# A change to a kernel

A Trainium2 kernel in raw Bass. Each change is traced through the code before it is run; then its result is given, and at the end why.

## The inputs

From the reference program:

~~~python
D_MODEL = 1024
BATCH = 1
SEQ = 256
DEPTH = 4
DEC_BATCH = 1
DEC_SEQ = 32
PAST_LEN = 512
CHUNK = 64
N_MIXERS = 3
N_POOL_LAYERS = (DEPTH + 2) // 3
N_ATTN_LAYERS = (DEPTH + 1) // 3
N_RWKV_LAYERS = DEPTH // 3
D_FF = 4 * D_MODEL
RMS_EPS = 1e-6
POOL_WINDOWS = (2, 4, 8, 16)
POOL_GROUPS = 4
POOL_GW = D_MODEL // POOL_GROUPS
POOL_HIST = max(POOL_WINDOWS) - 1
ATTN_HEADS = 8
ATTN_HEAD_DIM = D_MODEL // ATTN_HEADS
IDX_HEADS = 8
IDX_DIM = 64
TOPK_MAX = 256
ROPE_THETA = 500000.0
ROPE_FRACTION = 4
Q_BLOCK = 128
NEG_INF = -1e30
Q_W = ATTN_HEADS * ATTN_HEAD_DIM
OFF_K = Q_W
OFF_V = OFF_K + ATTN_HEAD_DIM
OFF_QI = OFF_V + ATTN_HEAD_DIM
OFF_KI = OFF_QI + IDX_HEADS * IDX_DIM
OFF_WI = OFF_KI + IDX_DIM
ATTN_IN_W = OFF_WI + IDX_HEADS
RWKV_HEAD = 64
RWKV_HEADS = D_MODEL // RWKV_HEAD
DECAY_LORA = 64
AAA_LORA = 64
GATE_LORA = 128
LNX_EPS = 64e-5
kernel_name = 'hybrid_pool_dsa_rwkv7_stream_step'
~~~

The reference program's inputs, by name, type and shape:

~~~text
x_prompt: float32 [1, 256, 1024]
x_sample: float32 [1, 32, 1024]
state_pool: float32 [2, 1, 15, 1024]
cache_k: float32 [1, 1, 512, 128]
cache_v: float32 [1, 1, 512, 128]
cache_kidx: float32 [1, 1, 512, 64]
state_shift: float32 [1, 1, 1, 1024]
state_wkv: float32 [1, 1, 16, 64, 64]
ln1_g: float32 [4, 1024]
ln2_g: float32 [4, 1024]
w_up: float32 [4, 1024, 4096]
w_down: float32 [4, 4096, 1024]
ln_f_g: float32 [1024]
pool_w: float32 [2, 4, 256, 256]
pool_scale: float32 [2, 1024]
attn_w_in: float32 [1, 1024, 1864]
attn_w_out: float32 [1, 1024, 1024]
rwkv_mix: float32 [1, 6, 1024]
rwkv_w0: float32 [1, 1024]
rwkv_w1: float32 [1, 1024, 64]
rwkv_w2: float32 [1, 64, 1024]
rwkv_a0: float32 [1, 1024]
rwkv_a1: float32 [1, 1024, 64]
rwkv_a2: float32 [1, 64, 1024]
rwkv_g1: float32 [1, 1024, 128]
rwkv_g2: float32 [1, 128, 1024]
rwkv_k_k: float32 [1, 1024]
rwkv_k_a: float32 [1, 1024]
rwkv_r_k: float32 [1, 16, 64]
rwkv_w_r: float32 [1, 1024, 1024]
rwkv_w_k: float32 [1, 1024, 1024]
rwkv_w_v: float32 [1, 1024, 1024]
rwkv_w_o: float32 [1, 1024, 1024]
rwkv_lnx_g: float32 [1, 1024]
rwkv_lnx_b: float32 [1, 1024]
~~~

## The kernel

This version passes the check below. Parts that the changes do not touch are left out, as marked.

~~~python
import concourse.bass as bass
from concourse import mybir
import numpy as np
F32, F32R = mybir.dt.float32, mybir.dt.float32r
ALU, ACT, AX = mybir.AluOpType, mybir.ActivationFunctionType, mybir.AxisListType
P = 128
D = 1024
C = D // P
SEQ, DEC = 256, 32
T = SEQ + DEC
PAST = 512
DEPTH = 4
FF = 4 * D
KT = 4
CW = 512
RAWS, SPLITS = 4, 2
# ... lines 17 to 29 left out
THETA = 500000.0
N = 64
CH = 32
NCH = T // CH
HEADS16 = D // N
KW = N + CH
# ... lines 36 to 47 left out
def shape_constants():
    pos = np.concatenate([np.arange(SEQ), PAST + np.arange(DEC)]).astype(np.float32)
    parts = {}
# ... lines 51 to 54 left out
    def rope(dim, block):
        half = dim // 4 // 2
        inv = np.float32(THETA) ** (-np.arange(half, dtype=np.float32) / np.float32(half))
# ... lines 58 to 68 left out
    parts["cos_i"], parts["sin_i"], parts["swap_i"] = rope(DI, DI)
    count = np.arange(HIST) + 1.0
# ... lines 71 to 77 stand in the diff
    parts["from_head"] = np.zeros((P, D))
    parts["from_head"][0:D // N] = to_head.transpose(1, 0, 2).reshape(D // N, D)
# ... lines 80 to 83 left out
    order, at = {}, 0
    for k, v in parts.items():
        order[k] = (at, v.shape[1])
        at += v.shape[1]
    return np.concatenate([v for v in parts.values()], axis=1).astype(np.float32), order
class Signal:
    def __init__(self, nc, name):
        self.sem, self.base = nc.alloc_semaphore(name), 0
    def at(self, k):
        return self.base + k
# ... lines 94 to 97 left out
        self.sem, self.n = nc.alloc_semaphore(name), 0
    def step(self, eng, ins):
        self.n += 1
        ins.then_inc(self.sem, 1)
        eng.wait_ge(self.sem, self.n)
def build(nc, A, O, const_order):
# ... lines 104 to 107 left out
    hi_at = raw_at + RAWS * KT * CW * 4
    lo_at = hi_at + SPLITS * KT * CW * 4
    work = lo_at + SPLITS * KT * CW * 4
    def at(name, offset, shape, dt=F32):
        return nc.alloc_sbuf_tensor_at(name, shape, dt, offset=offset)
    def unit(k):
        return work + k * UNIT
# ... lines 115 to 117 left out
        def take(self, name, shape, dt=F32):
            size = int(np.prod(shape[1:])) * 4
            t = at(name, self.next, shape, dt)
            self.next += (size + 31) // 32 * 32
            return t
# ... lines 123 to 128 left out
    ident, ones, head_ones = (fixed[:, k * P:(k + 1) * P] for k in range(3))
# ... lines 130 to 137 left out
    PS = nc.alloc_psum_tensor("PS", [P, 8, 512], F32)
# ... lines 139 to 141 left out
    consts = A["shape_constants"]
    def const_dram(name, rows=P):
        o, w = const_order[name]
        return consts[0:rows, o:o + w]
# ... lines 146 to 149 left out
    S = {n: Signal(nc, n) for n in (
# ... lines 151 to 153 left out
        "max_ready", "exp_ready", "prob_ready", "turned", "turned_out", "value_ready", "value_out", "taken",
        "repeated", "residual", "added", "pre_hi", "pre_lo", "lerp_ready", "in_hi",
# ... lines 156 to 162 stand in the diff
        return w[r0:r0 + KT * P, c0:c0 + width].rearrange("(k p) n -> p k n", p=P)
    chunks = []
# ... lines 165 to 167 left out
        for c0 in range(0, cols, CW):
# ... lines 169 to 215 left out
    def make_lo(dve, n, repeat=0, early=False):
        if n in split_early["lo"] or n >= len(chunks):
            return
        if early:
            split_early["lo"].add(n)
        width = chunks[n][1]
        dve.wait_ge(hi_made, n + 1)
        if repeat:
            nc.vector.tensor_tensor(w_lo[:, n % SPLITS, :, width:width + repeat],
                                    raw[:, n % RAWS, :, width - repeat:width],
                                    w_hi[:, n % SPLITS, :, width:width + repeat].bitcast(F32), ALU.subtract)
        nc.vector.tensor_tensor(w_lo[:, n % SPLITS, :, 0:width], raw[:, n % RAWS, :, 0:width],
                                w_hi[:, n % SPLITS, :, 0:width].bitcast(F32), ALU.subtract).then_inc(lo_made, 1)
    def use_chunk(slot, rhs_hi, rhs_lo, bank, first, last, width=CW, midway=None):
# ... lines 230 to 258 left out
    def norm_pe(pe, sq, bank=7):
# ... lines 260 to 263 left out
    def norm_dve(dve, gain, row, outs, bank=7):
# ... lines 265 to 282 left out
    after = dict(zip(STAGES, STAGES[1:]))
# ... lines 284 to 355 left out
        make_hi(act, end, early=True)
# ... lines 357 to 364 left out
        make_lo(dve, end, early=True)
# ... lines 366 to 374 left out
        load, pe_s, dve_s = S["stage_load"], S["stage_pe"], S["stage_dve"]
# ... lines 376 to 396 left out
                            .then_inc(S["load2"].sem, 16)
# ... lines 398 to 407 left out
                pe.wait_ge(S["load2"].sem, S["load2"].at(16 * (len(VEC_SOURCES) + 1)))
# ... lines 409 to 547 left out
    def project_residual(stage, key, src=None, halves=None, before=None, ready=None):
        a = first_chunk[key]
        act_s, dve_s = S["act2"], S["dve2"]
        with nc.Block() as block:
# ... lines 552 to 557 stand in the diff
                    before["act"](act)
                for k in () if halves else (0, KT):
# ... lines 560 to 592 left out
        squares_s, sum_s, inv_s, root_s, h_s, turned, tok_act, tok_dve, store = (S[n] for n in (
            "squares", "sum_ready", "var_ready", "rstd_ready", "h_ready", "turned", "act2", "dve2", "store"))
        parts = ((0, 2, P), (2, 3, DEC))
# ... lines 596 to 663 left out
        load, pe_s, dve_s, act_s, pool_s = (S[k] for k in ("stage_load", "stage_pe", "stage_dve", "stage_act",
                                                           "stage_pool"))
        in_hi, in_lo = S["in_hi"], S["in_lo"]
# ... lines 667 to 758 left out
                    sp.dma_start(O[2 + g][j, 0], rows[0:HIST, g, :]).then_inc(S["store"].sem, 16)
                sp.wait_ge(S["store"].sem, S["store"].at(32))
# ... lines 761 to 817 left out
        load, pe_s, dve_s, act_s, pool_s = (S[k] for k in ("stage_load", "stage_pe", "stage_dve", "stage_act",
                                                           "stage_pool"))
# ... lines 820 to 964 left out
                        .then_inc(S["store"].sem, 16)
                    sp.dma_start(O[5 + 2 * k][0, 0], tok[0:DEC, 2, :]).then_inc(S["store"].sem, 16)
# ... lines 967 to 1181 left out
                sp.wait_ge(S["store"].sem, S["store"].at(0))
    def stage_rwkv():
        a0 = first_chunk["rwkv_w_r"]
        load, pe_s, dve_s, act_s, pool_s = (S[k] for k in ("stage_load", "stage_pe", "stage_dve", "stage_act",
                                                           "stage_pool"))
# ... lines 1187 to 1190 left out
        bk = at("bk", unit(4), [P, 2, C, T])
# ... lines 1192 to 1197 left out
        ar = at("ar", unit(12), [P, 2, C, T])
# ... lines 1199 to 1212 left out
        HN = D // N
        to_head = at("to_head", unit(9) + 8192, [P, C, HN])
        g2 = at("gate_w2", hi_at, [P, D])
        inner = at("lora_inner", unit(14), [P, 3, T])
        last_decay = at("last_decay", unit(14) + 3456, [P, C, NCH])
        LAST = (SEQ, HS - 1)
        parts = ((1, 0, SEQ), (SEQ + 2, SEQ, DEC))
        lerp_s, in_hi, in_lo = S["lerp_ready"], S["in_hi"], S["in_lo"]
# ... lines 1221 to 1234 left out
                    sp.dma_start(dst[0:N, :], A[name][0]).then_inc(S["load2"].sem, 16)
                sp.dma_start(scan_keep[:, :], const_dram("scan_keep")).then_inc(S["load2"].sem, 16)
                sp.dma_start(to_head[:, :, :].rearrange("p c n -> p (c n)"), const_dram("to_head")) \
                    .then_inc(S["load2"].sem, 16)
# ... lines 1239 to 1241 left out
                        .then_inc(S["store"].sem, 16)
                load_ahead(sp, a0 + 5, a0 + 12)
                sp.wait_ge(S["store"].sem, S["store"].at(32))
# ... lines 1245 to 1279 left out
                        pe.wait_ge(S["load2"].sem, S["load2"].at(64))
# ... lines 1281 to 1480 left out
                def step(ins):
                    dve_own.step(dve, ins)
# ... lines 1483 to 1514 left out
        GT = 4 * CH
        PSLOTS, SSLOTS = SEQ // GT * HEADS16, HEADS16 // 4
        small_at = unit(14)
        v_tok, a_tok = at("v_tokens", hi_at, [P, PSLOTS, N]), at("a_tokens", hi_at + 8192, [P, PSLOTS, N])
        k_tok = at("k_tokens", hi_at + 16384, [P, PSLOTS, KW])
        b_tok = at("b_tokens", hi_at + 28672, [P, PSLOTS, KW])
        gram = at("gram", hi_at + 40960, [P, 2, PSLOTS, CH])
        inv = at("inverse", hi_at + 49152, [P, CH, CH])
        product = [at(f"product{i}", hi_at + 53248 + 1024 * i, [P, 256]) for i in range(2)]
        tail = Area(hi_at + 55296)
# ... lines 1525 to 1543 stand in the diff
        state_at.update({"s0": unit(7) + 6144, "s1": unit(10) + 16384})
# ... lines 1545 to 1553 stand in the diff
        def group(g):
            return slice(CH * g, CH * g + CH)
        tok_jobs = [(src, dst, g) for src, dst in ((v[:, :, :], v_tok), (ar[:, 0, :, :], a_tok), (t2[:, :, :], k_tok),
                                                   (t1[:, :, :], b_tok)) for g in range(2)]
        with nc.Block() as block:
# ... lines 1559 to 1565 stand in the diff
                sp.wait_ge(load.sem, load.at(48))
            @block.tensor
# ... lines 1568 to 1602 left out
            def _(dve):
# ... lines 1604 to 1610 stand in the diff
        act_s.close(5)
        dve_s.close(5)
        pool_s.close(1)
        (gram_a, gram_bc, gram_smp, masked_a, masked_bc, masked_smp, zeroed, inverted, spread_ak, based, applied, solved_out,
         applied_k, k_solved, carry_pe, carried, adds_pe, adds_out, y_own_out, step_pe, stepped, y_pe, y_out, rows_pe,
         rows_out, out_pe, out_made) = (S[n] for n in (
# ... lines 1617 to 1625 stand in the diff
            def slot(ng, half, c):
                return HEADS16 * ng + C * half + c
            @block.tensor
            def _(pe):
# ... lines 1630 to 1638 left out
                def gram_out(ng):
                    for c in range(C):
                        for g in range(4):
                            t = slice((4 * ng + g) * CH, (4 * ng + g + 1) * CH)
                            for kind in range(2):
                                for half in range(2):
                                    at0 = c * N + kind * CH
# ... lines 1646 to 1648 left out
                    mm.then_inc(gram_bc.sem, 1)
                def gram_sample():
                    t = slice(SEQ, T)
# ... lines 1652 to 1657 stand in the diff
                            f, c, at0 = half_of(h % 2), h // 2, h // 4 * P + N + kind * CH
                            mm = nc.tensor.matmul(PS[group(h % 4), 0, at0:at0 + CH], bk[f, kind, c, t], ar[f, 1, c, t],
                                                  start=True, stop=True)
                    mm.then_inc(gram_smp.sem, 1)
                def apply(diag, rhs, b, sig):
                    for s in range(8 * b, 8 * b + 8):
                        mm = nc.tensor.matmul(PS[:, 2 * b + s % 8 // 4, s % 4 * KW:(s % 4 + 1) * KW], diag[:, s, :],
                                              rhs[:, s, :], start=True, stop=True)
                    mm.then_inc(sig.sem, 1)
                def apply_sample(diag, rhs, bank, sig):
                    for s in range(SSLOTS):
                        mm = nc.tensor.matmul(PS[:, bank, s * KW:(s + 1) * KW], diag[:, s, :], rhs[:, s, :],
                                              start=True, stop=True)
                    mm.then_inc(sig.sem, 1)
                def carries(ng, q):
# ... lines 1673 to 1679 left out
                    mm.then_inc(carry_pe.sem, 1)
                def adds(ng, q):
# ... lines 1682 to 1694 left out
                    mm.then_inc(adds_pe.sem, 1)
                def sample_products(lhs, rhs, bank, at0, width):
                    for h in range(HEADS16):
                        col = at0 + h // 4 * width
# ... lines 1699 to 1743 stand in the diff
                    else:
                        pe.wait_ge(carried.sem, carried.at(i))
                    carries(ng, q)
                    if i:
                        pe.wait_ge(adds_out.sem, adds_out.at(i))
                        pe.wait_ge(y_own_out.sem, y_own_out.at(i))
                    adds(ng, q)
# ... lines 1751 to 1797 stand in the diff
            def _(pool):
                nc.gpsimd.memset(ak_diag[:, :, :], 0.0).then_inc(zeroed.sem, 1)
                nc.gpsimd.memset(x_diag[:, :, :], 0.0).then_inc(zeroed.sem, 1)
            @block.scalar
            def _(act):
                act.wait_ge(zeroed.sem, zeroed.at(1))
                act.wait_ge(masked_a.sem, masked_a.at(2))
                for g in range(4):
                    ins = nc.scalar.activation(ak_diag[group(g), :, group(g)], gram[group(g), 1, :, :], ACT.Copy)
# ... lines 1807 to 1814 stand in the diff
                                         PS[:, 2 * b:2 * b + 2, 0:4 * KW], ACT.Copy).then_inc(solved_out.sem, 1)
                banks = PS[:, 4:8, :]
                for i, (ng, q) in enumerate(quads()):
                    act.wait_ge(adds_pe.sem, adds_pe.at(i + 1))
                    nc.scalar.activation(add[:, 4 * ng:4 * ng + 4, 4 * q:4 * q + 4, :],
                                         banks[:, :, 0:4 * N].rearrange("p g (c n) -> p g c n", n=N), ACT.Copy) \
                        .then_inc(adds_out.sem, 1)
                    nc.scalar.activation(y[:, 4 * q:4 * q + 4, ng * GT:(ng + 1) * GT].rearrange("p c (g t) -> p g c t", t=CH),
# ... lines 1823 to 1835 stand in the diff
                nc.scalar.activation(y[:, :, SEQ:T].rearrange("p (i b) t -> p b i t", b=2),
                                     pair[:, :, 4 * N:4 * KW].rearrange("p b (i t) -> p b i t", t=CH), ACT.Copy) \
                    .then_inc(y_own_out.sem, 1)
                act.wait_ge(y_pe.sem, y_pe.at(2))
                for n in range(w_out, w_out + 2):
                    make_hi(act, n, early=True)
                for g in range(2):
                    act.wait_ge(out_pe.sem, out_pe.at(g + 1))
                    nc.scalar.activation(state_out[0:N, g, :].rearrange("p (b n) -> p b n", b=2),
# ... lines 1845 to 1851 stand in the diff
                sp.dma_start(from_head[0:HN, :, :].rearrange("p c n -> p (c n)"), const_dram("from_head", HN)) \
                    .then_inc(S["load2"].sem, 16)
                for g in range(2):
# ... lines 1855 to 1861 stand in the diff
                def step(ins):
                    dve_own.step(dve, ins)
                def substitute(x, first, end):
                    flat = x[:, :, :]
                    for s in range(first, end):
                        rows, cols = s, CH - 1 - s
                        tmp = product[s % 2][:, 0:rows * cols].rearrange("p (j t) -> p j t", t=cols)
                        step(V.tensor_tensor(tmp, flat[:, 0:s, s:s + 1].to_broadcast([P, rows, cols]),
                                             flat[:, s, s + 1:CH].unsqueeze(1).to_broadcast([P, rows, cols]), ALU.mult))
                        step(V.tensor_tensor(flat[:, 0:s, s + 1:CH], flat[:, 0:s, s + 1:CH], tmp, ALU.add))
                def diagonal(x):
                    step(V.memset(x[:, :, :].rearrange("p s t -> p (s t)")[:, 0:CH * CH:CH + 1], 1.0))
                for ng in range(2):
                    dve.wait_ge(gram_a.sem, gram_a.at(ng + 1))
                    V.tensor_tensor(gram[:, :, HEADS16 * ng:HEADS16 * (ng + 1), :],
                                    PS[:, 2 * ng:2 * ng + 2, :].rearrange("p b (s k n) -> p k (b s) n", k=2, n=CH),
# ... lines 1878 to 1884 stand in the diff
                        V.tensor_tensor(dst[:, HEADS16 * ng:HEADS16 * (ng + 1), N:KW],
                                        PS[:, 4 + 2 * ng:6 + 2 * ng, :].rearrange("p b (s k n) -> p k (b s) n", k=2, n=CH)
# ... lines 1887 to 1995 stand in the diff
            for q in range(2):
# ... lines 1997 to 2005 left out
            pe.wait_ge(S["load2"].sem, S["load2"].at(16))
            for q in range(2):
                for c in range(KT * q, KT * q + KT):
                    mm = nc.tensor.matmul(PS[:, c, 0:T], from_head[0:HN, c, :], var[0:HN, :], start=True, stop=True)
                mm.then_inc(spread_s.sem, 1)
# ... lines 2011 to 2013 left out
            ins.then_inc(S["gain_ready"].sem, 1)
# ... lines 2015 to 2022 left out
        def norm_heads_dve(dve):
# ... lines 2024 to 2033 left out
            V.reciprocal(var[0:HN, :], var[0:HN, :]).then_inc(inv_s_.sem, 1)
            dve.wait_ge(S["gain_ready"].sem, S["gain_ready"].at(1))
# ... lines 2036 to 2038 left out
            for q in range(2):
                dve.wait_ge(spread_s.sem, spread_s.at(q + 1))
                dve_own.step(dve, V.tensor_tensor(y[:, four(q), :], y[:, four(q), :], PS[:, four(q), 0:T], ALU.mult))
                V.tensor_tensor(y[:, four(q), :], y[:, four(q), :], bonus[:, four(q), :], ALU.add).then_inc(mixed_s.sem, 1)
# ... lines 2043 to 2052 stand in the diff
        key = stage.rstrip("0123")
        STAGE[key](*([int(stage[len(key):])] if key in ("mlp", "pool") else []))
# ... lines 2055 to 2066 left out
    constants, order = shape_constants()
# ... lines 2068 to 2077 left out
~~~

## The check

Each version is built for the chip and then run in the instruction-level simulator with its race detector on. The run must end, and the outputs must be finite and agree with the reference within bounds. A version can fail by a data race, a semaphore race, a deadlock, NaN or inf, wrong values, a read of memory that it has not written, or a refusal by the build. The simulator fills memory that was never written with NaN and refuses most reads of bytes that still belong to an earlier tile. The race detector takes semaphore waits and drains, with what follows from them, as order. Queue order serves between TensorE's matmuls and transposes, except in the row-tile case below; on another engine it does not order a compute instruction's write after an earlier compute instruction's read, whatever the distance. It also counts as data races, when nothing orders them, two engines on one PSUM bank and 32-partition quadrant, reads included; two matmuls from different row tiles of one tiling mode into one bank and quadrant; and two Pool instructions in which different Q7 cores both read or both write the same 16 partitions, the cores being counted from each operand's start partition. A wait on an engine's compute instruction covers its earlier compute instructions. Most reads of SBUF or PSUM bytes last written under another tensor's name are refused, padding included.

## Change 1, to the kernel above

~~~diff
--- before.py
+++ after.py
@@ -71,7 +71,7 @@
     parts["inv_count"] = np.broadcast_to(1.0 / count, (P, HIST))
     parts["scan_keep"] = np.broadcast_to((np.arange(T) % CH != 0) * 1.0, (P, T))
     t, s = np.arange(P)[:, None] % CH, np.arange(CH)[None, :]
-    parts["chunk_masks"] = np.concatenate([(s < t) * 1.0, (t <= s) * 1.0], axis=1)
+    parts["chunk_masks"] = np.concatenate([(s < t) * 1.0, (t <= s) * 1.0, (t < s) * 1.0], axis=1)
     parts["pair_eye"] = (np.arange(P)[:, None] % N == np.arange(N)[None, :]) * 1.0
     to_head = np.arange(D // N)[None, :, None] == 2 * np.arange(C)[:, None, None] + head_of[None, None, :]
     parts["to_head"] = to_head.transpose(2, 0, 1).reshape(P, D // N * C) * 1.0
@@ -156,7 +156,8 @@
         "in_lo", "y_copied", "mean_ready", "centred", "centred_sq", "spread_ready", "spread_inv", "root_ready",
         "mixed_ready", "gram_a", "gram_bc", "gram_smp", "masked_a", "masked_bc", "masked_smp", "zeroed", "inverted",
         "spread_ak", "based", "applied", "solved_out", "applied_k", "k_solved", "carry_pe", "carried", "adds_pe",
-        "adds_out", "y_own_out", "step_pe", "stepped", "y_pe", "y_out", "rows_pe", "rows_out", "out_pe", "out_made", "gain_ready",
+        "adds_out", "y_own_out", "step_pe", "stepped", "y_pe", "y_out", "rows_pe", "rows_out", "out_pe", "out_made", "gain_ready", "spread_x",
+        "power_pe", "power_out", "double_pe", "double_out", "deviation",
         "inner_done", "inner_out", "lora_done", "lora_out", "proj_out")}
     dve_own, act_own, pool_own = Own(nc, "dve_own"), Own(nc, "act_own"), Own(nc, "pool_own")
     def rows4(w, r0, c0, width=CW):
@@ -552,6 +553,8 @@
             @block.sync
             def _(sp):
                 load_ahead(sp, a, a + 4)
+                if before:
+                    before["sp"](sp)
             @block.scalar
             def _(act):
                 if before:
@@ -1525,19 +1528,17 @@
         va_s = tail.take("va_sample", [P, 2, SSLOTS, N])
         bk_s = tail.take("bk_sample", [P, 2, SSLOTS, KW])
         gram_s = tail.take("gram_sample", [P, 2, SSLOTS, CH])
-        inv_s = tail.take("inverse_sample", [P, CH, CH])
-        x_diag_s = tail.take("x_diag_sample", [P, SSLOTS, P])
+        gram_t = tail.take("gram_turned", [P, SSLOTS, CH])
         ak_diag_s = tail.take("ak_diag_sample", [P, SSLOTS, P])
+        power = [tail.take("power0", [P, 2, SSLOTS, P]), at("power1", unit(12) + 4096, [P, 2, SSLOTS, P])]
         x_diag = at("x_diag", unit(10), [P, PSLOTS, P])
         ak_diag = at("ak_diag", unit(6), [P, PSLOTS, P])
         solved = at("solved", unit(4), [P, PSLOTS, KW])
-        solved_s = at("solved_sample", unit(4) + 12288, [P, SSLOTS, KW])
         state_rows = at("state_rows", unit(4) + 13824, [P, HEADS16, N])
-        inv_back = at("inverse_back", unit(12) + 4096, [P, CH, CH])
         carry = at("carry", hi_at + 28672, [P, 8, C, KW])
-        carry_s = at("carry_sample", hi_at + 55296 + 5120, [P, C, KW])
+        carry_s = at("carry_sample", hi_at + 55296 + 8704, [P, C, KW])
         add = at("add", unit(10), [P, 8, C, N])
-        add_s = at("add_sample", hi_at + 55296 + 5120 + 3072, [P, C, N])
+        add_s = at("add_sample", hi_at + 55296 + 8704 + 3072, [P, C, N])
         y = at("y", unit(6), ARC)
         state_at = {n: unit(12) + 2048 * (n - 2) for n in range(2, 6)}
         state_at.update({n: unit(7) + 2048 * (n - 6) for n in range(6, 9)})
@@ -1545,9 +1546,9 @@
         states = {n: at(f"state_{n}", a, [P, C, N]) for n, a in state_at.items()}
         states[1] = add[:, 0, :, :]
         state_out = at("state_out", unit(4), [P, 2, D])
-        masks = at("masks", small_at, [P, 2, CH])
-        pair_eye = at("pair_eye", small_at + 256, [P, N])
-        to_head = at("to_head_again", small_at + 512, [P, C, HN])
+        masks = at("masks", small_at, [P, 3, CH])
+        pair_eye = at("pair_eye", small_at + 384, [P, N])
+        to_head = at("to_head_again", small_at + 640, [P, C, HN])
         from_head = at("from_head_again", unit(4) + 8192, [P, C, P])
         def half_of(i):
             return slice(N * i, N * i + N)
@@ -1559,7 +1560,7 @@
             @block.sync
             def _(sp):
                 sp.dma_start(masks[:, :, :].rearrange("p a b -> p (a b)"),
-                             consts[:, const_order["chunk_masks"][0]:const_order["chunk_masks"][0] + 2 * CH]) \
+                             const_dram("chunk_masks")) \
                     .then_inc(load.sem, 16)
                 sp.dma_start(pair_eye[:, :], const_dram("pair_eye")).then_inc(load.sem, 16)
                 sp.dma_start(to_head[:, :, :].rearrange("p c n -> p (c n)"), const_dram("to_head")).then_inc(load.sem, 16)
@@ -1604,7 +1605,7 @@
                 copy_out(dve, 1, dve_s)
             @block.gpsimd
             def _(pool):
-                nc.gpsimd.memset(x_diag_s[:, :, :], 0.0)
+                nc.gpsimd.memset(power[0][:, :, :, :], 0.0)
                 nc.gpsimd.memset(ak_diag_s[:, :, :], 0.0).then_inc(pool_s.sem, 1)
         load.close(48)
         pe_s.close(10)
@@ -1617,9 +1618,12 @@
             "gram_a", "gram_bc", "gram_smp", "masked_a", "masked_bc", "masked_smp", "zeroed", "inverted", "spread_ak",
             "based", "applied", "solved_out", "applied_k", "k_solved", "carry_pe", "carried", "adds_pe", "adds_out",
             "y_own_out", "step_pe", "stepped", "y_pe", "y_out", "rows_pe", "rows_out", "out_pe", "out_made"))
+        spread_x, power_pe, power_out, double_pe, double_out = (S[n] for n in (
+            "spread_x", "power_pe", "power_out", "double_pe", "double_out"))
         strict = masks[:, 0, :].unsqueeze(1).unsqueeze(1)
         upto = masks[:, 1, :].unsqueeze(1).unsqueeze(1)
         w_out = first_chunk["rwkv_w_o"]
+        CHAIN = (1, 2, 3, 8, 4, 5, 6, 7)
         with nc.Block() as block:
             def quads():
                 return [(ng, q) for ng in range(2) for q in range(2)]
@@ -1652,6 +1656,10 @@
                     for h in range(HEADS16):
                         f, c, at0 = half_of(h % 2), h // 2, h // 4 * P
                         nc.tensor.matmul(PS[group(h % 4), 0, at0:at0 + N], ar[f, 0, c, t], bk[f, :, c, t],
+                                         start=True, stop=True)
+                    for h in range(HEADS16):
+                        f, c, at0 = half_of(h % 2), h // 2, h // 4 * CH
+                        nc.tensor.matmul(PS[group(h % 4), 1, at0:at0 + CH], bk[f, 0, c, t], ar[f, 0, c, t],
                                          start=True, stop=True)
                     for kind in range(2):
                         for h in range(HEADS16):
@@ -1699,45 +1707,68 @@
                         mm = nc.tensor.matmul(PS[half_of(h % 2), bank + h // 2 % 2, col:col + width],
                                               lhs(group(h % 4), h // 4), rhs(group(h % 4), h // 4), start=True, stop=True)
                     return mm
-                def step(n, bank):
+                def doubling(level):
+                    now = power[level % 2]
+                    if level:
+                        pe.wait_ge(power_out.sem, power_out.at(level))
+                    if level < 4:
+                        for kind in range(2 if level < 3 else 1):
+                            for s in range(SSLOTS):
+                                mm = nc.tensor.matmul(PS[:, 1 + kind, s * P:(s + 1) * P], now[:, 1 - kind, s, :],
+                                                      now[:, kind, s, :], start=True, stop=True)
+                        mm.then_inc(power_pe.sem, 1)
+                    if level:
+                        pe.wait_ge(double_out.sem, double_out.at(level))
+                    for s in range(SSLOTS):
+                        out = PS[:, 3, s * KW:(s + 1) * KW]
+                        nc.tensor.matmul(out, now[:, 0, s, :], bk_s[:, 0, s, :], start=True, stop=False)
+                        mm = nc.tensor.matmul(out, ident, bk_s[:, 0, s, :], start=False, stop=True)
+                    mm.then_inc(double_pe.sem, 1)
+                def step(j):
+                    n = CHAIN[j]
                     for q in range(2):
-                        if n != 8:
-                            if n > 1:
-                                pe.wait_ge(stepped.sem, stepped.at(2 * (n - 2) + q + 1))
+                        if j:
+                            pe.wait_ge(stepped.sem, stepped.at(2 * (j - 1) + q + 1))
                         for c in range(4 * q, 4 * q + 4):
                             for half in range(2):
                                 f = half_of(half)
                                 w = carry[f, n, c, 0:N] if n != 8 else carry_s[f, c, 0:N]
-                                mm = nc.tensor.matmul(PS[f, bank + q, c % 4 * N:(c % 4 + 1) * N], w,
+                                mm = nc.tensor.matmul(PS[f, 4 + q, c % 4 * N:(c % 4 + 1) * N], w,
                                                       (states[n] if n != 8 else states["s0"])[f, c, :],
                                                       start=True, stop=True)
                         mm.then_inc(step_pe.sem, 1)
-                def outputs(n):
+                def outputs(j):
+                    n = CHAIN[j]
                     for c in range(C):
                         for half in range(2):
                             f = half_of(half)
                             w = carry[f, n, c, N:KW] if n != 8 else carry_s[f, c, N:KW]
-                            at0 = n % 2 * 256 + c * CH
-                            mm = nc.tensor.matmul(PS[f, n // 2, at0:at0 + CH],
+                            bank, at0 = (n // 2, n % 2 * 256 + c * CH) if n != 8 else (6, c * CH)
+                            mm = nc.tensor.matmul(PS[f, bank, at0:at0 + CH],
                                                   (states[n] if n != 8 else states["s0"])[f, c, :], w,
                                                   start=True, stop=True)
                     if n % 2 or n == 8:
                         mm.then_inc(y_pe.sem, 1)
                 gram_pair(0)
                 gram_pair(1)
+                pe.wait_ge(masked_a.sem, masked_a.at(1))
+                gram_sample()
                 gram_out(0)
                 gram_out(1)
-                pe.wait_ge(masked_a.sem, masked_a.at(1))
-                gram_sample()
+                pe.wait_ge(masked_smp.sem, masked_smp.at(1))
+                pe.wait_ge(spread_ak.sem, spread_ak.at(2))
+                for level in range(5):
+                    doubling(level)
                 pe.wait_ge(inverted.sem, inverted.at(1))
-                for b in range(4):
-                    if b == 0:
-                        pe.wait_ge(masked_smp.sem, masked_smp.at(1))
-                    apply(x_diag, b_tok, b, applied)
-                pe.wait_ge(spread_ak.sem, spread_ak.at(1))
+                pe.wait_ge(spread_x.sem, spread_x.at(1))
+                pe.wait_ge(double_out.sem, double_out.at(5))
+                apply(x_diag, b_tok, 0, applied)
+                apply(x_diag, b_tok, 1, applied)
                 for b in range(4):
                     pe.wait_ge(solved_out.sem, solved_out.at(b + 1))
                     apply(ak_diag, solved, b, applied_k)
+                    if b < 2:
+                        apply(x_diag, b_tok, b + 2, applied)
                 for i, (ng, q) in enumerate(quads()):
                     if i == 0:
                         pe.wait_ge(k_solved.sem, k_solved.at(4))
@@ -1751,47 +1782,38 @@
                 pe.wait_ge(carried.sem, carried.at(4))
                 pe.wait_ge(adds_out.sem, adds_out.at(4))
                 pe.wait_ge(y_own_out.sem, y_own_out.at(4))
+                pe.wait_ge(load.sem, load.at(16))
                 for c in range(C):
-                    if c == 0:
-                        pe.wait_ge(load.sem, load.at(16))
-                    mm = nc.tensor.transpose(PS[:, 3, c * N:(c + 1) * N],
+                    mm = nc.tensor.transpose(PS[:, 6, c * N:(c + 1) * N],
                                              state_rows[0:N, 2 * c:2 * c + 2, :].rearrange("v h k -> v (h k)"),
                                              ident[0:N, 0:N])
                 mm.then_inc(rows_pe.sem, 1)
-                pe.wait_ge(inverted.sem, inverted.at(2))
-                apply_sample(x_diag_s, bk_s[:, 0, :, :], 7, applied)
+                apply_sample(ak_diag_s, bk_s[:, 0, :, :], 7, applied_k)
+                step(0)
+                outputs(0)
+                pe.wait_ge(k_solved.sem, k_solved.at(5))
                 pe.wait_ge(rows_out.sem, rows_out.at(1))
-                step(1, 5)
+                sample_products(lambda g, s: va_s[g, 1, s, :], lambda g, s: bk_s[g, 0, s, :], 6, 0, KW) \
+                    .then_inc(carry_pe.sem, 1)
+                step(1)
                 outputs(1)
-                pe.wait_ge(spread_ak.sem, spread_ak.at(2))
-                pe.wait_ge(solved_out.sem, solved_out.at(5))
-                apply_sample(ak_diag_s, solved_s, 7, applied_k)
-                step(2, 5)
+                pe.wait_ge(carried.sem, carried.at(5))
+                sample_products(lambda g, s: bk_s[g, 1, s, 0:N], lambda g, s: va_s[g, 0, s, :], 6, 0, N)
+                sample_products(lambda g, s: va_s[g, 0, s, :], lambda g, s: bk_s[g, 1, s, N:KW], 6, 4 * N, CH) \
+                    .then_inc(adds_pe.sem, 1)
+                step(2)
                 outputs(2)
-                pe.wait_ge(k_solved.sem, k_solved.at(5))
-                sample_products(lambda g, s: va_s[g, 1, s, :], lambda g, s: solved_s[g, s, :], 3, 0, KW) \
-                    .then_inc(carry_pe.sem, 1)
-                step(3, 5)
-                outputs(3)
-                pe.wait_ge(carried.sem, carried.at(5))
-                sample_products(lambda g, s: bk_s[g, 1, s, 0:N], lambda g, s: va_s[g, 0, s, :], 3, 0, N)
-                sample_products(lambda g, s: va_s[g, 0, s, :], lambda g, s: bk_s[g, 1, s, N:KW], 3, 4 * N, CH) \
-                    .then_inc(adds_pe.sem, 1)
-                for n in range(4, 8):
-                    step(n, 5)
-                    if n == 6:
-                        pe.wait_ge(adds_out.sem, adds_out.at(5))
-                        pe.wait_ge(y_own_out.sem, y_own_out.at(5))
-                    outputs(n)
-                pe.wait_ge(stepped.sem, stepped.at(14))
-                step(8, 5)
-                outputs(8)
+                pe.wait_ge(adds_out.sem, adds_out.at(5))
+                pe.wait_ge(y_own_out.sem, y_own_out.at(5))
+                for j in range(3, 8):
+                    step(j)
+                    outputs(j)
                 for g in range(2):
-                    pe.wait_ge(stepped.sem, stepped.at(14 + 2 * g))
-                    if g == 0:
-                        pe.wait_ge(y_out.sem, y_out.at(4))
+                    pe.wait_ge(stepped.sem, stepped.at(16))
+                    if g:
+                        pe.wait_ge(y_out.sem, y_out.at(3))
                     for c in range(C):
-                        mm = nc.tensor.transpose(PS[0:N, 2 * g + c // 4, c % 4 * P:(c % 4 + 1) * P],
+                        mm = nc.tensor.transpose(PS[0:N, 4 + 2 * g + c // 4, c % 4 * P:(c % 4 + 1) * P],
                                                  states[(8, "s1")[g]][:, c, :], ident)
                     mm.then_inc(out_pe.sem, 1)
             @block.gpsimd
@@ -1807,8 +1829,26 @@
                 ins.then_inc(spread_ak.sem, 1)
                 act.wait_ge(masked_smp.sem, masked_smp.at(1))
                 for g in range(4):
+                    nc.scalar.activation(power[0][group(g), 0, :, group(g)], gram_s[group(g), 0, :, :], ACT.Copy)
+                    nc.scalar.activation(power[0][group(g), 1, :, group(g)], gram_t[group(g), :, :], ACT.Copy)
                     ins = nc.scalar.activation(ak_diag_s[group(g), :, group(g)], gram_s[group(g), 1, :, :], ACT.Copy)
                 ins.then_inc(spread_ak.sem, 1)
+                for level in range(5):
+                    if level < 4:
+                        kinds = 2 if level < 3 else 1
+                        act.wait_ge(power_pe.sem, power_pe.at(level + 1))
+                        if level:
+                            act.wait_ge(double_pe.sem, double_pe.at(level))
+                        nc.scalar.activation(power[(level + 1) % 2][:, 0:kinds, :, :].rearrange("p k s n -> p k (s n)"),
+                                             PS[:, 1:1 + kinds, :], ACT.Copy).then_inc(power_out.sem, 1)
+                    act.wait_ge(double_pe.sem, double_pe.at(level + 1))
+                    nc.scalar.activation(bk_s[:, 0, :, :], PS[:, 3, 0:4 * KW].rearrange("p (s n) -> p s n", n=KW), ACT.Copy) \
+                        .then_inc(double_out.sem, 1)
+                act.wait_ge(inverted.sem, inverted.at(1))
+                act.wait_ge(zeroed.sem, zeroed.at(2))
+                for g in range(2):
+                    ins = nc.scalar.activation(x_diag[group(g), :, group(g)], gram[group(g), 0, :, :], ACT.Copy)
+                ins.then_inc(spread_x.sem, 1)
                 for b in range(4):
                     act.wait_ge(applied.sem, applied.at(b + 1))
                     nc.scalar.activation(solved[:, 8 * b:8 * b + 8, :].rearrange("p (b s) n -> p b (s n)", b=2),
@@ -1823,13 +1863,10 @@
                                          banks[:, :, 4 * N:4 * KW].rearrange("p g (c t) -> p g c t", t=CH), ACT.Copy) \
                         .then_inc(y_own_out.sem, 1)
                 act.wait_ge(rows_pe.sem, rows_pe.at(1))
-                nc.scalar.activation(states["s0"][:, :, :], PS[:, 3, :].rearrange("p (c n) -> p c n", n=N), ACT.Copy) \
+                nc.scalar.activation(states["s0"][:, :, :], PS[:, 6, :].rearrange("p (c n) -> p c n", n=N), ACT.Copy) \
                     .then_inc(rows_out.sem, 1)
-                act.wait_ge(applied.sem, applied.at(5))
-                nc.scalar.activation(solved_s[:, :, :], PS[:, 7, 0:4 * KW].rearrange("p (s n) -> p s n", n=KW), ACT.Copy) \
-                    .then_inc(solved_out.sem, 1)
                 act.wait_ge(adds_pe.sem, adds_pe.at(5))
-                pair = PS[:, 3:5, :]
+                pair = PS[:, 6:8, :]
                 nc.scalar.activation(add_s[:, :, :].rearrange("p (i b) n -> p b i n", b=2),
                                      pair[:, :, 0:4 * N].rearrange("p b (i n) -> p b i n", n=N), ACT.Copy) \
                     .then_inc(adds_out.sem, 1)
@@ -1845,7 +1882,7 @@
                                          PS[0:N, 2 * g:2 * g + 2, :], ACT.Copy).then_inc(out_made.sem, 1)
             @block.sync
             def _(sp):
-                sp.wait_ge(gram_smp.sem, gram_smp.at(1))
+                sp.wait_ge(gram_bc.sem, gram_bc.at(2))
                 sp.dma_start(state_rows[0:N, :, :], A["state_wkv"][0, 0].rearrange("h v k -> v h k")) \
                     .then_inc(load.sem, 16)
                 sp.wait_ge(y_pe.sem, y_pe.at(1))
@@ -1855,7 +1892,6 @@
                     sp.wait_ge(out_made.sem, out_made.at(g + 1))
                     sp.dma_start(O[12 + g][0, 0].rearrange("h v k -> v h k"),
                                  state_out[0:N, g, :].rearrange("v (h k) -> v h k", k=N)).then_inc(S["store"].sem, 16)
-                sp.wait_ge(S["store"].sem, S["store"].at(32))
             @block.vector
             def _(dve):
                 V = nc.vector
@@ -1878,7 +1914,16 @@
                                     strict.to_broadcast([P, 2, HEADS16, CH]), ALU.mult).then_inc(masked_a.sem, 1)
                 dve.wait_ge(masked_a.sem, masked_a.at(2))
                 step(V.transpose(inv[:, :, :], gram[:, 0, :, :].rearrange("p s n -> p n s")))
-                substitute(inv, 1, 16)
+                substitute(inv, 1, 8)
+                dve.wait_ge(gram_smp.sem, gram_smp.at(1))
+                grams_s = PS[:, 0, :].rearrange("p (s k n) -> p k s n", k=4, n=CH)
+                V.tensor_tensor(gram_s[:, :, :, :], grams_s[:, 0:2, :, :], strict.to_broadcast([P, 2, SSLOTS, CH]),
+                                ALU.mult)
+                V.tensor_tensor(gram_t[:, :, :], PS[:, 1, 0:SSLOTS * CH].rearrange("p (s n) -> p s n", n=CH),
+                                masks[:, 2, :].unsqueeze(1).to_broadcast([P, SSLOTS, CH]), ALU.mult)
+                V.tensor_tensor(bk_s[:, :, :, N:KW], grams_s[:, 2:4, :, :], upto.to_broadcast([P, 2, SSLOTS, CH]),
+                                ALU.mult).then_inc(masked_smp.sem, 1)
+                substitute(inv, 8, 22)
                 for ng in range(2):
                     dve.wait_ge(gram_bc.sem, gram_bc.at(ng + 1))
                     for kind, dst in enumerate((b_tok, k_tok)):
@@ -1887,109 +1932,105 @@
                                         [:, kind, :, :],
                                         masks[:, 1, :].unsqueeze(1).to_broadcast([P, HEADS16, CH]), ALU.mult) \
                             .then_inc(masked_bc.sem, 1)
-                dve.wait_ge(gram_smp.sem, gram_smp.at(1))
-                grams_s = PS[:, 0, :].rearrange("p (s k n) -> p k s n", k=4, n=CH)
-                step(V.tensor_tensor(gram_s[:, :, :, :], grams_s[:, 0:2, :, :], strict.to_broadcast([P, 2, SSLOTS, CH]),
-                                     ALU.mult))
-                V.tensor_tensor(bk_s[:, :, :, N:KW], grams_s[:, 2:4, :, :], upto.to_broadcast([P, 2, SSLOTS, CH]),
-                                ALU.mult).then_inc(masked_smp.sem, 1)
-                substitute(inv, 16, CH - 1)
+                substitute(inv, 22, CH - 1)
                 diagonal(inv)
+                V.transpose(gram[:, 0, :, :].rearrange("p s n -> p n s"), inv[:, :, :]).then_inc(inverted.sem, 1)
+                dve.wait_ge(inverted.sem, inverted.at(1))
                 dve.wait_ge(zeroed.sem, zeroed.at(2))
-                for g in range(4):
-                    ins = V.transpose(x_diag[group(g), :, group(g)].rearrange("p s n -> p n s"), inv[group(g), :, :])
-                ins.then_inc(inverted.sem, 1)
-                pad = gram[:, 0, PSLOTS - (CH - SSLOTS):PSLOTS, :]
-                dve.wait_ge(masked_smp.sem, masked_smp.at(1))
-                step(V.tensor_copy(inv_back[:, 0:SSLOTS, :], gram_s[:, 0, :, :]))
-                step(V.tensor_copy(inv_back[:, SSLOTS:CH, :], pad))
-                step(V.transpose(inv_s[:, :, :], inv_back[:, :, :].rearrange("p s n -> p n s")))
-                substitute(inv_s, 1, 8)
+                for g in range(2, 4):
+                    ins = V.tensor_copy(x_diag[group(g), :, group(g)], gram[group(g), 0, :, :])
+                ins.then_inc(spread_x.sem, 1)
+                def decays(ng, q):
+                    n4, c4 = slice(4 * ng, 4 * ng + 4), slice(4 * q, 4 * q + 4)
+                    V.tensor_tensor(carry[:, n4, c4, 0:N],
+                                    pair_eye[:, :].unsqueeze(1).unsqueeze(1).to_broadcast([P, 4, 4, N]),
+                                    last_decay[:, c4, n4].rearrange("p c n -> p n c").unsqueeze(3)
+                                    .to_broadcast([P, 4, 4, N]), ALU.mult).then_inc(based.sem, 1)
+                dve.wait_ge(spread_x.sem, spread_x.at(2))
+                dve.wait_ge(spread_ak.sem, spread_ak.at(1))
+                decays(1, 0)
+                decays(1, 1)
+                dve.wait_ge(double_out.sem, double_out.at(5))
+                V.tensor_tensor(carry_s[:, :, 0:N], pair_eye[:, :].unsqueeze(1).to_broadcast([P, C, N]),
+                                last_decay[:, :, 8:9].to_broadcast([P, C, N]), ALU.mult).then_inc(based.sem, 1)
                 for b in range(4):
                     dve.wait_ge(applied_k.sem, applied_k.at(b + 1))
                     out = k_tok[:, 8 * b:8 * b + 8, :].rearrange("p (b s) n -> p b (s n)", b=2)
                     V.tensor_tensor(out, out, PS[:, 2 * b:2 * b + 2, 0:4 * KW], ALU.add).then_inc(k_solved.sem, 1)
-                substitute(inv_s, 8, 13)
+                    if b == 1:
+                        dve.wait_ge(applied.sem, applied.at(4))
+                        decays(0, 0)
+                    if b == 2:
+                        decays(0, 1)
                 banks = PS[:, 0:4, 0:4 * KW].rearrange("p g (c n) -> p g c n", n=KW)
-                def decay_of(n0, n1, c0, c1):
-                    return last_decay[:, c0:c1, n0:n1].rearrange("p c n -> p n c")
+                dve.wait_ge(based.sem, based.at(5))
                 for i, (ng, q) in enumerate(quads()):
                     c4 = slice(4 * q, 4 * q + 4)
                     n4 = slice(4 * ng, 4 * ng + 4)
-                    step(V.tensor_tensor(carry[:, n4, c4, 0:N],
-                                         pair_eye[:, :].unsqueeze(1).unsqueeze(1).to_broadcast([P, 4, 4, N]),
-                                         decay_of(4 * ng, 4 * ng + 4, 4 * q, 4 * q + 4).unsqueeze(3)
-                                         .to_broadcast([P, 4, 4, N]), ALU.mult))
                     dve.wait_ge(carry_pe.sem, carry_pe.at(i + 1))
                     V.tensor_tensor(carry[:, n4, c4, 0:N], carry[:, n4, c4, 0:N], banks[:, :, :, 0:N], ALU.add)
                     V.tensor_tensor(carry[:, n4, c4, N:KW],
                                     ar[:, 1, c4, ng * GT:(ng + 1) * GT].rearrange("p c (g t) -> p g c t", t=CH),
                                     banks[:, :, :, N:KW], ALU.add).then_inc(carried.sem, 1)
-                    substitute(inv_s, *((13, 17), (17, 21), (21, 26), (26, 31))[i])
-                diagonal(inv_s)
-                step(V.transpose(inv_back[:, :, :].rearrange("p s n -> p n s"), inv_s[:, :, :]))
-                for g in range(4):
-                    ins = V.tensor_copy(x_diag_s[group(g), :, group(g)], inv_back[group(g), 0:SSLOTS, :])
-                ins.then_inc(inverted.sem, 1)
-                step(V.tensor_tensor(carry_s[:, :, 0:N], pair_eye[:, :].unsqueeze(1).to_broadcast([P, C, N]),
-                                     last_decay[:, :, 8:9].to_broadcast([P, C, N]), ALU.mult))
-                def advance(n, bank, dst, extra):
+                def advance(j):
+                    n = CHAIN[j]
+                    dst, extra = (states[n + 1], add[:, n, :, :]) if n != 8 else (states["s1"], add_s)
                     for q in range(2):
                         c4 = slice(4 * q, 4 * q + 4)
-                        dve.wait_ge(step_pe.sem, step_pe.at(2 * (n - 1) + q + 1))
+                        dve.wait_ge(step_pe.sem, step_pe.at(2 * j + q + 1))
                         V.tensor_tensor(dst[:, c4, :], extra[:, c4, :],
-                                        PS[:, bank + q, 0:4 * N].rearrange("p (c n) -> p c n", n=N), ALU.add) \
+                                        PS[:, 4 + q, 0:4 * N].rearrange("p (c n) -> p c n", n=N), ALU.add) \
                             .then_inc(stepped.sem, 1)
-                def finish(bank):
-                    n0 = 2 * bank
-                    dve.wait_ge(y_pe.sem, y_pe.at(bank + 1))
-                    if bank == 4:
-                        out, ps = y[:, :, SEQ:T], PS[:, 4, 0:256].rearrange("p (c t) -> p c t", t=CH)
-                    elif bank == 0:
+                def finish(order, n):
+                    dve.wait_ge(y_pe.sem, y_pe.at(order + 1))
+                    if n == 8:
+                        out, ps = y[:, :, SEQ:T], PS[:, 6, 0:256].rearrange("p (c t) -> p c t", t=CH)
+                    elif n == 0:
                         out, ps = y[:, :, CH:2 * CH], PS[:, 0, 256:512].rearrange("p (c t) -> p c t", t=CH)
                     else:
-                        out = y[:, :, n0 * CH:(n0 + 2) * CH].rearrange("p c (n t) -> p n c t", t=CH)
-                        ps = PS[:, bank, :].rearrange("p (n c t) -> p n c t", n=2, t=CH)
+                        out = y[:, :, n * CH:(n + 2) * CH].rearrange("p c (n t) -> p n c t", t=CH)
+                        ps = PS[:, n // 2, :].rearrange("p (n c t) -> p n c t", n=2, t=CH)
                     V.tensor_tensor(out, out, ps, ALU.add).then_inc(y_out.sem, 1)
                 dve.wait_ge(adds_out.sem, adds_out.at(4))
                 dve.wait_ge(y_own_out.sem, y_own_out.at(4))
-                advance(1, 5, states[2], add[:, 1, :, :])
-                finish(0)
-                advance(2, 5, states[3], add[:, 2, :, :])
                 dve.wait_ge(applied_k.sem, applied_k.at(5))
                 V.tensor_tensor(bk_s[:, 1, :, :], bk_s[:, 1, :, :], PS[:, 7, 0:4 * KW].rearrange("p (s n) -> p s n", n=KW),
                                 ALU.add).then_inc(k_solved.sem, 1)
+                advance(0)
+                finish(0, 0)
                 dve.wait_ge(carry_pe.sem, carry_pe.at(5))
-                pair = PS[:, 3:5, 0:4 * KW].rearrange("p b (i n) -> p b i n", n=KW)
+                pair = PS[:, 6:8, 0:4 * KW].rearrange("p b (i n) -> p b i n", n=KW)
                 V.tensor_tensor(carry_s[:, :, 0:N].rearrange("p (i b) n -> p b i n", b=2),
                                 carry_s[:, :, 0:N].rearrange("p (i b) n -> p b i n", b=2), pair[:, :, :, 0:N], ALU.add)
                 V.tensor_tensor(carry_s[:, :, N:KW].rearrange("p (i b) n -> p b i n", b=2),
                                 ar[:, 1, :, SEQ:T].rearrange("p (i b) n -> p b i n", b=2), pair[:, :, :, N:KW], ALU.add) \
                     .then_inc(carried.sem, 1)
-                advance(3, 5, states[4], add[:, 3, :, :])
-                finish(1)
-                for n in range(4, 8):
-                    advance(n, 5, states[n + 1], add[:, n, :, :])
-                    if n % 2:
-                        finish(n // 2)
-                    if n >= 6:
-                        make_lo(dve, w_out + n - 6, early=True)
+                advance(1)
+                advance(2)
+                finish(1, 2)
                 dve.wait_ge(adds_out.sem, adds_out.at(5))
                 dve.wait_ge(y_own_out.sem, y_own_out.at(5))
-                advance(8, 5, states["s1"], add_s)
-                finish(4)
+                advance(3)
+                finish(2, 8)
+                for j in range(4, 8):
+                    advance(j)
+                    if j % 2:
+                        finish((j + 1) // 2, CHAIN[j] - 1)
+                    if j >= 6:
+                        make_lo(dve, w_out + j - 6, early=True)
         load.close(16)
         for sig, n in ((gram_a, 2), (gram_bc, 2), (gram_smp, 1), (masked_a, 2), (masked_bc, 4), (masked_smp, 1),
-                       (zeroed, 2), (inverted, 2), (spread_ak, 2), (applied, 5), (solved_out, 5), (applied_k, 5),
+                       (zeroed, 2), (inverted, 1), (spread_ak, 2), (spread_x, 2), (based, 5), (power_pe, 4),
+                       (power_out, 4), (double_pe, 5), (double_out, 5), (applied, 4), (solved_out, 4), (applied_k, 5),
                        (k_solved, 5), (carry_pe, 5), (carried, 5), (adds_pe, 5), (adds_out, 5), (y_own_out, 5),
                        (step_pe, 16), (stepped, 16), (y_pe, 5), (y_out, 5), (rows_pe, 1), (rows_out, 1),
-                       (out_pe, 2), (out_made, 2), (S["store"], 32)):
+                       (out_pe, 2), (out_made, 2)):
             sig.close(n)
         ysq = at("y_squared", unit(10), ARC)
         gain = at("gate_gain", unit(11), ARC)
         mean_s, centred, squared_s, spread_s, inv_s_, root_s, mixed_s, deviation_s = (S[n] for n in (
             "mean_ready", "centred", "centred_sq", "spread_ready", "spread_inv", "root_ready", "mixed_ready",
-            "based"))
+            "deviation"))
         def four(q):
             return slice(KT * q, KT * q + KT)
         def norm_heads_pe(pe):
@@ -2043,10 +2084,12 @@
                 dve.wait_ge(in_hi.sem, in_hi.at(q + 1))
                 V.tensor_tensor(x_lo[:, four(q), :], y[:, four(q), :], x_hi[:, four(q), :].bitcast(F32), ALU.subtract) \
                     .then_inc(in_lo.sem, 1)
-        before = {"act": norm_heads_act, "dve": norm_heads_dve, "pe": norm_heads_pe}
+        def states_stored(sp):
+            sp.wait_ge(S["store"].sem, S["store"].at(32))
+        before = {"sp": states_stored, "act": norm_heads_act, "dve": norm_heads_dve, "pe": norm_heads_pe}
         project_residual("rwkv", "rwkv_w_o", halves=(x_hi, x_lo), before=before, ready=in_lo)
         for sig, n in ((mean_s, 2), (centred, 2), (squared_s, 2), (deviation_s, 1), (inv_s_, 1), (root_s, 1),
-                       (spread_s, 2), (mixed_s, 2), (in_hi, 2), (in_lo, 2), (S["load2"], 16), (S["gain_ready"], 1)):
+                       (spread_s, 2), (mixed_s, 2), (in_hi, 2), (in_lo, 2), (S["load2"], 16), (S["store"], 32), (S["gain_ready"], 1)):
             sig.close(n)
     STAGE = {"input": stage_input, "mlp": stage_mlp, "output": stage_output, "pool": stage_pool, "attn": stage_attn, "rwkv": stage_rwkv}
     for stage in STAGES:
~~~

### Trace

1. Inventory.
- `chunk_masks` gains a third block; new semaphores are added; `before["sp"]` is called in `project_residual`.
- The tail is re-laid: `gram_t`, `power[0]`, `power[1]` at `unit(12) + 4096`. `carry_s` and `add_s` move; `masks` grows, `pair_eye` and `to_head` shift.
- Pool zeroes `power[0]`.
- PE: `gram_sample` adds bank 1; `doubling` uses banks 1 to 3; `CHAIN` orders steps on banks 4 and 5; samples use banks 6 and 7; final transposes go to banks 4 to 7.
- ACT: spreads, doubling copies, half of `x_diag`, sample copies.
- DVE: one inverse, the other half of `x_diag`, `decays`, reordered `advance` and `finish`.
- SP: `state_rows` waits on `gram_bc`; the store wait moves to the next block.

2. Space of the tail, in bytes from `hi_at + 55296`: `va_s` 0 to 2048, `bk_s` to 5120, `gram_s` to 6144, `gram_t` to 6656, `ak_diag_s` to 8704, `power[0]` (2·4·128·4 = 4096) to 12800. `carry_s` takes 8704 to 11776 and `add_s` 11776 to 13824. The old tail ended at 14336, so nothing grows. Does `carry_s` trample `power[0]`? DVE writes it after `double_out.at(5)`, which ACT raises after PE's last doubling. `add_s` is written after later PE work. Closed.

3. `power[1]` covers part of `ar[:, 0]`. ACT writes it after `power_pe.at(1)`; PE reaches that after every gram matmul. States 4 and 5 reuse the bytes later, after level 3 has been read. The order holds through `double_out`.

4. Masks: `gram_t` has partition = `bk` time and column = `ar` time, so keeping `t < s` is the transpose of the strict mask. Doubling kind 0 computes `now[1].T @ now[0]`, the square; powers 1, 2, 4, 8, 16 are covered by five levels for a 32-step chunk. The arithmetic agrees.

5. Doubling handshakes. Level 0: PE writes banks 1, 2, 3 after `masked_smp.at(1)` and `spread_ak.at(2)`, so DVE's reads of banks 1 to 3 are past. Level 1 waits `power_out.at(1)` and `double_out.at(1)`. Level 4 only waits `power_out.at(4)` and `double_out.at(4)`. ACT makes 4 and 5 increments, as closed. Before overwriting `power[(level + 1) % 2]` ACT waits `double_pe.at(level)`, the last reader. No cycle.

6. `x_diag` is filled by two engines. ACT: `for g in range(2)` ... `ins.then_inc(spread_x.sem, 1)`. DVE: `for g in range(2, 4)` ... `ins.then_inc(spread_x.sem, 1)`. Their sum is 2, as `(spread_x, 2)` says. What does PE wait for? `pe.wait_ge(inverted.sem, inverted.at(1))`, `pe.wait_ge(spread_x.sem, spread_x.at(1))`, `pe.wait_ge(double_out.sem, double_out.at(5))`. Then `apply(x_diag, b_tok, 0, applied)` reads `diag[:, s, :]` on all 128 partitions.

7. Does another line supply the missing half? `inverted` is raised by DVE at the transpose, before DVE's own copies. `double_out` reaches 5 on ACT before ACT's `x_diag` copies. So neither covers either half. The two spreads both start after `inverted.at(1)` and nothing orders one against the other. Value 1 can come from ACT or from DVE, and the second increment is unordered with PE's wait. That is a semaphore race. Behind it lies a data race on whichever half is still being written, and the read could see zeros there. DVE's own `dve.wait_ge(spread_x.sem, spread_x.at(2))` needs both, so it is sound.

8. `decays(1, q)` writes `carry[:, 4:8]`, offsets 40960 to 53248, over `gram` and `inverse`. Readers: the `gram` kind 0 copies by `spread_x.at(2)`, kind 1 by `spread_ak.at(1)`. `decays(0, q)` covers `b_tok`; `applied.at(4)` passes its last reader. Order holds.

9. Apply sequence on PE: x0, x1, then k0, x2, k1, x3, k2, k3. ACT's `solved_out` 1 to 4 follow `applied` 1 to 4. DVE at b = 1 waits `applied.at(4)`, needing x3, which needs only `solved_out.at(2)`. No deadlock.

10. Chain: n = 1, 2, 3, 8, 4, 5, 6, 7. j = 0 has no wait; j = 1 needs `stepped` 1 and 2; j = 3 needs 5 and 6; j = 7 needs 13 and 14. `y_pe` rises at n = 1, 3, 8, 5, 7, matching finishes (0,0), (1,2), (2,8), (3,4), (4,6). The sample copies in banks 6 and 7 end before `outputs(3)` by `adds_out.at(5)` and `y_own_out.at(5)`. Consistent.

11. Final states. PE writes `PS[0:N, 4 + 2 * g + c // 4, ...]`, banks 4, 5 then 6, 7. ACT's unchanged context line reads `PS[0:N, 2 * g:2 * g + 2, :]`, banks 0, 1 then 2, 3. So `state_out` gets y partials: outputs 12 and 13 are wrong. There is also a conflict: DVE's `finish(4, 6)` reads bank 3 after `stepped` reaches 16, while PE's g = 1 transposes need only `stepped.at(16)` and `y_out.at(3)`. ACT's read of bank 3, partitions 0 to 63, is therefore unordered with DVE's. The Trainium skill's PSUM page counts two engines reading one bank and quadrant as a collision.

12. The moved store wait: `state_out` is read by DMA until the next block's `states_stored`, and `(S["store"], 32)` is closed there. The new count matches; the omitted load lines do not affect the finding.

13. Ranking. The `spread_x.at(1)` wait is reached before the chain and is ambiguous on every schedule, since ACT and DVE increment it unordered. The `x_diag` data race follows from that same wait; the bank 3 conflict and wrong states come much later. The forecast is a semaphore race at PE's wait for `spread_x`, with a data race as the nearest alternative.

Verdict before the run: it fails with a semaphore race (chance of passing: 2 in 100).

### Result

The version failed with a semaphore race.

~~~text
SemaphoreRace: Activation (I-8092) increments semaphore 179:spread_x from 1 to 2 and is not ordered after PE (I-7222)'s wait for it >= 1, which can be met by DVE (I-8284) (incremented it to 1) and also by this update: on hardware the wait may pass after either.
~~~

## Trying a fix

Steps 6 and 7 found it: semaphore 179 is `spread_x`; PE's I-7222 waits for 1, met by DVE's I-8284 or Activation's I-8092. The repair must count both halves of `x_diag`. Step 11's stale banks in the `state_out` copy are mended too.

~~~diff
--- before.py
+++ after.py
@@ -1761,5 +1761,5 @@
                     doubling(level)
                 pe.wait_ge(inverted.sem, inverted.at(1))
-                pe.wait_ge(spread_x.sem, spread_x.at(1))
+                pe.wait_ge(spread_x.sem, spread_x.at(2))
                 pe.wait_ge(double_out.sem, double_out.at(5))
                 apply(x_diag, b_tok, 0, applied)
@@ -1880,5 +1880,5 @@
                     act.wait_ge(out_pe.sem, out_pe.at(g + 1))
                     nc.scalar.activation(state_out[0:N, g, :].rearrange("p (b n) -> p b n", b=2),
-                                         PS[0:N, 2 * g:2 * g + 2, :], ACT.Copy).then_inc(out_made.sem, 1)
+                                         PS[0:N, 4 + 2 * g:6 + 2 * g, :], ACT.Copy).then_inc(out_made.sem, 1)
             @block.sync
             def _(sp):
~~~

A wait for 2 needs both increments, so neither is left uncounted and all of `x_diag` is written before `apply`. Neither producer needs PE's later work, so no deadlock follows. The copy now reads banks 4 to 7, where the final transposes land, clear of `finish(4, 6)` on bank 3. The counts stay. The main risk is the moved store wait, because left-out lines of the next block might reuse `state_out` bytes early. Chance of passing: 82 in 100.

The patched version passed the check.

The pass confirms that the two edits together clear the check; neither hunk was tested alone, and the patched version was not run on a chip. The patch cures the fault: PE waits for both halves that `apply` reads, with no order beyond that need, and the split of the copies stays. Letting DVE copy all four groups and raise `spread_x` once, with its waits and its close set to 1, would by the code also serve, at the price of that split; it was not run. The forecast's doubt about the next block rested on left-out lines.

## Why change 1 failed

The deciding rule, borne out by the message and the pass, is that a wait for a count on a semaphore raised by equal increments, as `spread_x` is here, is sound only if any increment it leaves uncounted is ordered after the wait or after those it counted. Here neither held. Before the change DVE alone filled `x_diag`, and its last piece raised `inverted`, which PE awaited.

A second rule governs the final states: a copy out of PSUM has to name the banks that PE wrote. Before the change both sides used `2 * g`.

A chip would be exposed too. The matmul reads all 128 partitions of `x_diag`, and the Trainium skill's architecture overview says engines run in parallel unless a semaphore orders them. PE could read a half not yet filled; this was not run on a chip.

The trace in hindsight. Steps 6 and 7 decided it, and they hold. The byte sums of step 2, the range 40960 to 53248 in step 8 and the `stepped` values in step 10 recount correctly.

Step 11's second fault stands in the failing version. The patched version does not have it, because it reads `4 + 2 * g:6 + 2 * g`. The wrong values and the bank 3 conflict were not run separately. Its phrase "y partials" is too wide for bank 0: `CHAIN` has no 0, so columns 0 to 255 of that bank still hold the products that DVE reads after `carry_pe`. Output 12 is wrong either way. The pass supports steps 8, 9 and 10 in the simulator only. Step 12 leaned on left-out lines for the next block.

To carry over. When a change splits the filling of one buffer between two engines that increment one semaphore, check that each wait on it counts every increment whose data the waiter reads, and that any increment it leaves uncounted is ordered after the wait or after those it counted. Otherwise give each producer its own semaphore and wait on each one that is needed. When PSUM output moves to other banks, check that the evacuating copy's bank slice moved with it.
